# A change to a kernel

A Trainium2 kernel in Tile for eight cores. Each change is traced through the code before it is run; then its result is given, and at the end why.

## The inputs

From the reference program:

~~~python
D_MODEL = 1024
BATCH = 1
SEQ = 256
DEPTH = 1
HEAD_DIM = 64
ROT_DIM = HEAD_DIM // 4
ROPE_THETA = 500000.0
QBLK = 128
DA_HEADS = 4
DA_V_DIM = 2 * HEAD_DIM
DA_QK_W = DA_HEADS * 2 * HEAD_DIM
DA_V_W = DA_HEADS * DA_V_DIM
DIL_PAIRS = ((128, 1), (512, 4), (2048, 16))
DIL_GROUPS = len(DIL_PAIRS)
DIL_HEADS = 8
DIL_W = DIL_HEADS * HEAD_DIM
IN_COLS = 2 * DA_QK_W + DA_V_W + 3 * DIL_GROUPS * DIL_W + 2 * D_MODEL
N_EXPERTS = 32
TOP_K = 4
D_FF = D_MODEL
SWIGLU_ALPHA = 1.702
SWIGLU_LIMIT = 7.0
MOE_BLK = 128
DN_ALPHA = (2 * DEPTH) ** 0.25
DN_BETA = (8 * DEPTH) ** -0.25
EPS = 1e-5
kernel_name = "hybrid_diffattn_dilated_moe_deepnorm"
_drawn_inputs = setup_float32
def setup_float32(seed: int = 0) -> dict:
    key = jax.random.key(0)
    ks = jax.random.split(key, 24)
    f32 = jnp.float32
    L = DEPTH
    def nrm(k, shape, scale):
        return jax.random.normal(k, shape, f32) * scale
    return {
        "x": nrm(ks[0], (BATCH, SEQ, D_MODEL), 1.0),
        "w_in": nrm(ks[1], (L, D_MODEL, IN_COLS), D_MODEL ** -0.5),
        "b_gate": nrm(ks[2], (L, 2 * D_MODEL), 0.02),
        "lam_q1": nrm(ks[3], (L, HEAD_DIM), 0.1),
        "lam_k1": nrm(ks[4], (L, HEAD_DIM), 0.1),
        "lam_q2": nrm(ks[5], (L, HEAD_DIM), 0.1),
        "lam_k2": nrm(ks[6], (L, HEAD_DIM), 0.1),
        "subln_g": 1.0 + nrm(ks[7], (L, DA_V_DIM), 0.02),
        "w_oa": nrm(ks[8], (L, DA_V_W, D_MODEL), DA_V_W ** -0.5),
        "w_ob": nrm(ks[9], (L, DIL_W, D_MODEL), DIL_W ** -0.5),
        "w_o": nrm(ks[10], (L, D_MODEL, D_MODEL), DN_BETA * D_MODEL ** -0.5),
        "ln1_g": 1.0 + nrm(ks[11], (L, D_MODEL), 0.02),
        "ln1_b": nrm(ks[12], (L, D_MODEL), 0.02),
        "w_router": nrm(ks[13], (L, D_MODEL, N_EXPERTS), D_MODEL ** -0.5),
        "b_router": nrm(ks[14], (L, N_EXPERTS), 0.01),
        "w_gu": nrm(ks[15], (L, N_EXPERTS, D_MODEL, 2 * D_FF), D_MODEL ** -0.5),
        "b_gu": nrm(ks[16], (L, N_EXPERTS, 2 * D_FF), 0.02),
        "w_down": nrm(ks[17], (L, N_EXPERTS, D_FF, D_MODEL), DN_BETA * D_FF ** -0.5),
        "b_down": nrm(ks[18], (L, N_EXPERTS, D_MODEL), 0.02),
        "ln2_g": 1.0 + nrm(ks[19], (L, D_MODEL), 0.02),
        "ln2_b": nrm(ks[20], (L, D_MODEL), 0.02),
    }
def setup_float32(seed=0):
    import zlib
    import numpy as np
    out = dict(_drawn_inputs(seed))
    spreads = {}
    factors = {'b_gate': 7.744,
     'lam_q1': 4.492,
     'lam_k1': 3.65,
     'lam_q2': 8.0,
     'subln_g': 5.358,
     'b_router': 4.492,
     'b_gu': 8.0,
     'b_down': 6.44,
     'ln2_g': 2.835,
     'ln2_b': 2.949}
    for name, (base, spread) in spreads.items():
        noise = np.random.default_rng([zlib.crc32(name.encode()), seed]).standard_normal(out[name].shape)
        drawn = base * np.exp(spread * noise) if base else spread * noise
        out[name] = __import__('jax').numpy.asarray(drawn.astype(out[name].dtype))
    for name, factor in factors.items():
        out[name] = (out[name] * factor).astype(out[name].dtype)
    return out
def setup_inputs():
    return {k: jnp.asarray(v).astype(jnp.bfloat16) for k, v in setup_float32(0).items()}
~~~

## The kernel

This version passes the check below.

~~~python
import numpy as np
import ml_dtypes
from concourse import mybir
import concourse.bass as bass
BF = mybir.dt.bfloat16
F32 = mybir.dt.float32
ALU = mybir.AluOpType
ACT = mybir.ActivationFunctionType
AX = mybir.AxisListType
RG = [list(range(8))]
EPS = 1e-5
ALPHA = 2.0 ** 0.25
NEG = -1e30
CAP = 128
RING = 29
DEPTH = 3
def input_shard_spec():
    A = ("core_a", "core_b", "hbm")
    return {
        "w_in": (None, None, A),
        "w_gu": (None, A, None, None),
        "b_gu": (None, A, None),
        "w_down": (None, A, None, None),
        "b_down": (None, A, None),
    }
def _tables():
    bf = ml_dtypes.bfloat16
    ident = np.eye(128)
    a = np.arange(128)[:, None]
    b = np.arange(128)[None, :]
    m = lambda ok: np.where(ok, 0.0, NEG)
    masks = [m(a <= b), m(b <= a),
             m((a - b) % 4 == 0), m((b <= a) & ((a - b) % 4 == 0)),
             m((a - b) % 16 == 0), m((b <= a) & ((a - b) % 16 == 0))]
    inv = (500000.0 ** (-np.arange(0, 16, 2, dtype=np.float32) / 16)).astype(np.float32)
    ang = np.arange(256, dtype=np.float32)[:, None] * inv[None, :]
    C = np.ones((64, 256))
    S = np.zeros((64, 256))
    C[0:8] = np.cos(ang).T
    C[8:16] = np.cos(ang).T
    S[0:8] = np.sin(ang).T
    S[8:16] = np.sin(ang).T
    C = np.concatenate([C, C], 0)
    S = np.concatenate([S, S], 0)
    swap = np.zeros((128, 128))
    for p in range(128):
        swap[p, (p + 64) % 128] = 1
    rot = np.zeros((128, 128))
    for h in (0, 64):
        for i in range(8):
            rot[h + 8 + i, h + i] = -1
            rot[h + i, h + 8 + i] = 1
    rots = rot @ swap
    U = (a < b).astype(np.float64)
    iota = np.tile(np.arange(256)[None, :], (128, 1))
    wsum = (np.arange(240)[None, :] - 112 == np.arange(128)[:, None] % 16).astype(np.float64)
    blob = np.concatenate([ident, *masks, C, S, swap, rot, rots, U, wsum, iota], 1).astype(bf)
    pj = np.arange(128) // 64
    pq = np.arange(128) % 16
    same = (pj[:, None] == pj[None, :]) & (pq[:, None] == pq[None, :])
    f = np.concatenate([same / 1024.0, np.eye(128)], 1).astype(np.float32)
    dm = np.zeros((8, 128, 256))
    par = np.zeros((8, 128, 1), np.float32)
    for r in range(8):
        par[r] = r % 2
        qi = (r % 2) * 128 + np.arange(128)[:, None]
        dm[r] = m(np.arange(256)[None, :] <= qi)
    sel = np.zeros((32, 8, 128))
    for p in range(128):
        j, c, q = p // 64, (p // 16) % 4, p % 16
        sel[j * 16 + q, c, p] = 1
        for i in range(4):
            sel[4 * i + c, 4 + i, p] = 1
    return blob, f, dm.astype(bf), par, sel.reshape(32, 1024).astype(bf)
def kernel(tc, ins, outs):
    nc = tc.nc
    V, SC, PE, SY = nc.vector, nc.scalar, nc.tensor, nc.sync
    blob_np, f_np, dm_np, par_np, sel_np = _tables()
    blob_d = nc.inline_tensor(blob_np, name="tblob")
    f_d = nc.inline_tensor(f_np, name="tf32")
    dm_d = nc.inline_tensor(dm_np, name="tdmask")
    par_d = nc.inline_tensor(par_np, name="tpar")
    sel_d = nc.inline_tensor(sel_np, name="tsel")
    ps_id = nc.sync.partition_id()
    pv_id = nc.vector.partition_id()
    nosync = mybir.DependencyInfo(mybir.DependencyClass.NoSync, mybir.DependencyReason.DATA)
    dep = mybir.DependencyInfo(mybir.DependencyClass.Sync, mybir.DependencyReason.DATA)
    x, w_in = ins["x"], ins["w_in"]
    from contextlib import ExitStack
    es = ExitStack()
    const = es.enter_context(tc.tile_pool(name="const", bufs=1))
    ring = es.enter_context(tc.tile_pool(name="ring", bufs=RING))
    att = ExitStack()
    apool = att.enter_context(tc.tile_pool(name="att", bufs=1))
    def after(i, ref):
        tc.add_manual_dep(i.ins, ref.ins.name, nosync, reason="order")
        return i
    def warmup(pp, n, rhs, nm):
        wp = pp.tile([128, 512], F32, name=nm)
        for i in range(n):
            PE.matmul(wp[:], lhsT=ident, rhs=rhs, start=True, stop=True)
    stream = []
    def sdma(out, in_):
        i = SY.dma_start(out=out, in_=in_)
        if len(stream) >= DEPTH:
            tc.add_manual_dep(i.ins, stream[-DEPTH].ins.name, dep, reason="throttle")
        stream.append(i)
        return i
    SC.preload_act_table_set("natural_log_exp_and_others")
    xt = apool.tile([128, 2, 1024], BF, tag="t2", name="xt")
    ident_t = const.tile([128, 128], BF, name="ident")
    ident = ident_t[:]
    SC.dma_start(out=ident, in_=blob_d[:, 0:128])
    for t in range(2):
        SC.dma_start(out=xt[:, t, :], in_=x[0, t * 128:(t + 1) * 128, :])
    wint = []
    for i in range(4):
        w = ring.tile([128, 2048], BF, tag="ring", name=f"win{i}")
        for h in range(2):
            k = 2 * i + h
            SY.dma_start(out=w[:, h * 1024:(h + 1) * 1024], in_=w_in[0, k * 128:(k + 1) * 128, :])
        wint.append(w)
    blob = const.tile([128, 2288], BF, name="blob")
    SY.dma_start(out=blob[:], in_=blob_d[:, 128:2416])
    o = 0
    def cut(n):
        nonlocal o
        r = blob[:, o:o + n]
        o += n
        return r
    masks, ropeC, ropeS, swap, rot, rots, U, wsum, iota = [cut(n) for n in (768, 256, 256, 128, 128, 128, 128, 240, 256)]
    small = []
    ld = lambda out, in_: small.append((out, in_))
    dmask = const.tile([128, 256], BF, name="dmask")
    ld(dmask[:], dm_d[bass.ds(ps_id, 1), :, :].rearrange("o p n -> (o p) n"))
    par = const.tile([128, 1], F32, name="par")
    ld(par[:], par_d[bass.ds(ps_id, 1), :, :].rearrange("o p n -> (o p) n"))
    lamt = const.tile([128, 4, 64], BF, name="lamt")
    for i, nm in enumerate(("lam_q1", "lam_q2", "lam_k1", "lam_k2")):
        ld(lamt[:, i, :], ins[nm][0:1, :].broadcast_to([128, 64]))
    subg = const.tile([128, 1], BF, name="subg")
    ld(subg[:], ins["subln_g"][0, :].unsqueeze(1))
    bg = const.tile([128, 2], BF, name="bg")
    for g in range(2):
        for h in range(2):
            ld(bg[h * 64:(h + 1) * 64, g:g + 1],
               ins["b_gate"][0, bass.ds(ps_id * 64 + (g * 1024 + h * 512), 64)].unsqueeze(1))
    woa = const.tile([128, 4, 128], BF, name="woa")
    wob = const.tile([128, 8, 128], BF, name="wob")
    for h in range(2):
        cs = bass.ds(ps_id * 64 + h * 512, 64)
        ld(woa[:, :, h * 64:(h + 1) * 64], ins["w_oa"][0, :, cs].rearrange("(h v) n -> v h n", v=128))
        for qb in range(2):
            ld(wob[qb * 64:(qb + 1) * 64, :, h * 64:(h + 1) * 64],
               ins["w_ob"][0, :, cs].rearrange("(r d) n -> d r n", d=64))
    wo = const.tile([128, 1024], BF, name="wo")
    for h in range(2):
        ld(wo[h * 64:(h + 1) * 64, :], ins["w_o"][0, bass.ds(ps_id * 64 + h * 512, 64), :])
    xo = const.tile([32, 1024], BF, name="xo")
    for j in range(2):
        ld(xo[j * 16:(j + 1) * 16, :], x[0, bass.ds(ps_id * 16 + j * 128, 16), :])
    selt = const.tile([32, 1024], BF, name="selt")
    ld(selt[:], sel_d[:, :])
    ft = const.tile([128, 256], F32, name="ft")
    ld(ft[:], f_d[:, :])
    Bst, identf = ft[:, 0:128], ft[:, 128:256]
    lnraw = const.tile([16, 256], BF, name="lnraw")
    for i, nm in enumerate(("ln1_g", "ln1_b", "ln2_g", "ln2_b")):
        ld(lnraw[4 * i:4 * i + 4, :], ins[nm][0, :].rearrange("(c n) -> c n", c=4))
    wr = const.tile([128, 8, 32], BF, name="wr")
    ld(wr[:], ins["w_router"][0].rearrange("(k p) e -> p k e", p=128))
    br = const.tile([32, 32], BF, name="br")
    ld(br[:], ins["b_router"][0:1, :].broadcast_to([32, 32]))
    bgu = const.tile([64, 128], BF, name="bgu")
    ld(bgu[:], ins["b_gu"][0].rearrange("e (f p) -> (e f) p", p=128))
    bd = const.tile([4, 1024], BF, name="bd")
    ld(bd[:], ins["b_down"][0])
    def feed():
        for _ in range(2):
            if small:
                out, in_ = small.pop(0)
                SY.dma_start(out=out, in_=in_)
    Wgu, Wd = [], []
    for e in range(4):
        g, d = [], []
        for k in range(8):
            w = ring.tile([128, 2048], BF, tag="ring", name=f"wg{e}_{k}")
            for h in range(2):
                sdma(w[:, h * 1024:(h + 1) * 1024], ins["w_gu"][0, e, k * 128:(k + 1) * 128, h * 1024:(h + 1) * 1024])
                feed()
            g.append(w)
        for k in range(4):
            w = ring.tile([128, 2048], BF, tag="ring", name=f"wd{e}_{k}")
            for a in range(2):
                sdma(w[:, a * 1024:(a + 1) * 1024], ins["w_down"][0, e, (2 * k + a) * 128:(2 * k + a + 1) * 128, :])
                feed()
            d.append(w)
        Wgu.append(g)
        Wd.append(d)
    epsl = const.tile([128, 1], F32, name="epsl")
    V.memset(epsl[:], EPS)
    epsd = const.tile([128, 1], F32, name="epsd")
    V.memset(epsd[:], 128.0 * EPS)
    ones = const.tile([128, 128], BF, name="ones")
    V.memset(ones[:], 1.0)
    X1 = apool.tile([128, 8, 256], BF, name="X1")
    X2 = apool.tile([128, 8, 256], BF, name="X2")
    YA = const.tile([128, 8, 256], BF, name="YA")
    yr = const.tile([128, 2, 1024], BF, name="yr")
    hall = const.tile([128, 2, 1024], BF, name="hall")
    Gall = const.tile([128, 2, 32], F32, name="Gall")
    coll = ExitStack()
    pend = []
    def open_coll(outs, n):
        c = coll.enter_context(tc.collective(replica_groups=RG, shared_outs=outs, sems=n))
        pend[:] = [c, list(c.sems), {}]
    def send(out, in_, **kw):
        c, sems, inc = pend
        sm = sems.pop(0)
        inc[str(out)] = (sm, c.remote_dma_broadcast_einops(out, in_, remote_sem=sm, **kw))
    def recv(out):
        c, sems, inc = pend
        c.wait_inc(*inc[str(out)], acquire=[out])
    open_coll([X1[:], X2[:], YA[:], yr[:], hall[:], Gall[:]], 6)
    PX = apool.tile([128, 8, 256], BF, name="PX")
    PXs = apool.tile([128, 8, 256], BF, name="PXs")
    warm = apool.tile([128, 512], BF, name="warm")
    V.memset(warm[:], 0.0)
    with tc.psum_pool(name="pp1", bufs=1) as pp:
        wp = pp.tile([128, 512], F32, tag="wp", name="wp")
        for i in range(8):
            PE.matmul(wp[:], lhsT=warm[:, 0:128], rhs=warm[:], start=True, stop=True)
        xT = apool.tile([128, 8, 256], BF, tag="t1", name="xT")
        for hf in range(2):
            pt = pp.tile([128, 4, 256], BF, name=f"xTp{hf}")
            for kk in range(4):
                for t in range(2):
                    k = hf * 4 + kk
                    PE.transpose(pt[:, kk, t * 128:(t + 1) * 128], xt[:, t, k * 128:(k + 1) * 128], ident)
            if hf == 0:
                V.tensor_copy(xT[:, 0:4, :], pt[:])
            else:
                SC.copy(xT[:, 4:8, :], pt[:])
        acc = [pp.tile([128, 2, 256], F32, name=f"acc{i}") for i in range(4)]
        for k in range(8):
            wv = apool.tile([128, 8, 2, 64], BF, tag="wv", bufs=3, name=f"wv{k}")
            V.tensor_copy(wv[:], wint[k // 2][:, (k % 2) * 1024:(k % 2 + 1) * 1024].rearrange("k (h s d) -> k s h d", h=2, s=8))
            for S in range(8):
                PE.matmul(acc[S // 2][:, S % 2, :], lhsT=wv[:, S].rearrange("k h d -> k (h d)"), rhs=xT[:, k, :],
                          start=(k == 0 and S % 2 == 0), stop=(k == 7), skip_group_check=True)
        wp = pp.tile([128, 512], F32, tag="wp", name="wp2")
        for i in range(13):
            PE.matmul(wp[:], lhsT=ident, rhs=wv[:, 0:4].rearrange("k s h d -> k (s h d)"), start=True, stop=True)
        for i in range(4):
            if i < 2:
                V.tensor_copy(PX[:, 2 * i:2 * i + 2, :], acc[i][:])
            else:
                SC.copy(PX[:, 2 * i:2 * i + 2, :], acc[i][:])
    pv = PX[:].rearrange("p (a b) n -> p a b n", b=2)
    psv = PXs[:].rearrange("p (a b) n -> p a b n", b=2)
    for b in range(2):
        V.tensor_copy(psv[:, :, b, :], pv[:, :, 1 - b, :])
    send(X1[:], PX[:], rearrange="R p S n -> S p R n")
    send(X2[:], PXs[:], rearrange="R p S n -> S p R n")
    recv(X1[:])
    recv(X2[:])
    XC = apool.tile([128, 6, 256], BF, tag="t1", name="XC")
    XS = apool.tile([128, 6, 256], BF, tag="t2", name="XS")
    for lo, hi in ((0, 1), (1, 6)):
        for T, tab in ((XC, ropeC), (XS, ropeS)):
            V.tensor_mul(T[:, lo:hi, :], X1[:, lo:hi, :], tab.unsqueeze(1).broadcast_to([128, hi - lo, 256]))
    XC2 = apool.tile([128, 256], BF, name="XC2")
    XS2 = apool.tile([128, 256], BF, name="XS2")
    V.tensor_mul(XC2[:], X2[:, 0, :], ropeC)
    V.tensor_mul(XS2[:], X2[:, 0, :], ropeS)
    bgf = const.tile([128, 2], F32, name="bgf")
    Ta = const.tile([128, 256], F32, name="Ta")
    Tb = const.tile([128, 256], F32, name="Tb")
    gts = ((Ta, 0), (Tb, 1))
    V.tensor_scalar(bgf[:], bg[:], -1.0, None, ALU.mult)
    for T, i in gts:
        SC.activation(T[:], X1[:, 6 + i, :], ACT.Exp, bias=bgf[:, i:i + 1], scale=-1.0)
    qk = [apool.tile([128, 2, 256], BF, name=f"qk{g}") for g in range(3)]
    qd = apool.tile([64, 2, 128], BF, name="qd")
    kd = apool.tile([64, 2, 256], BF, name="kd")
    Vt = apool.tile([128, 2, 192], BF, name="Vt")
    Vd = apool.tile([128, 2, 128], BF, name="Vd")
    par_r = pv_id % 2
    Y = apool.tile([128, 256], BF, name="Y")
    P1 = apool.tile([128, 768], BF, name="P1")
    P0 = apool.tile([128, 384], BF, name="P0")
    PD = apool.tile([128, 2, 256], BF, name="PD")
    Ab = apool.tile([128, 256], BF, name="Ab")
    At = apool.tile([128, 256], F32, name="At")
    PT1 = apool.tile([128, 6, 128], BF, name="PT1")
    PT0 = apool.tile([128, 3, 128], BF, name="PT0")
    PTd = apool.tile([128, 2, 128], BF, name="PTd")
    yb = apool.tile([128, 128], BF, name="yb")
    ob = apool.tile([128, 128], BF, name="ob")
    sqj = apool.tile([128, 128], F32, name="sqj")
    st = lambda n, w: apool.tile([128, w], F32, name=n)
    den, mx, nb = st("den", 4), st("mx", 4), st("nb", 4)
    rd, wd2, ssq, rs = st("rd", 4), st("wd2", 2), st("ssq", 1), st("rs", 1)
    subf = const.tile([128, 1], F32, name="subf")
    al = const.tile([128, 2], F32, name="al")
    with tc.psum_pool(name="pp2", bufs=1) as pp:
        rp = lambda n, sh=[128, 2, 256], dt=F32: pp.tile(sh, dt, tag="rp", bufs=4, name=n)
        def roped(dst, xc, xsn, sw, first):
            PE.matmul(dst, lhsT=(swap if sw else ident), rhs=xc, start=first, stop=False, skip_group_check=True)
            PE.matmul(dst, lhsT=(rots if sw else rot), rhs=xsn, start=False, stop=True, skip_group_check=True)
        wp = rp("wp3", [128, 512])
        for i in range(3):
            PE.matmul(wp[:], lhsT=ident, rhs=X1[:, 0:2, :], start=True, stop=True)
        vp = pp.tile([128, 2, 2, 128], BF, tag="v", bufs=2, name="vp")
        for i, (xc, xsn) in enumerate(((XC[:, 0, :], XS[:, 0, :]), (XC2[:], XS2[:]))):
            t = rp(f"rpd{i}")
            roped(t[:, 0, :], xc, xsn, 0, True)
            roped(t[:, 1, :], xc, xsn, 1, False)
            V.tensor_copy(qd[:, i, :], t[0:64, 0, bass.ds(par_r * 128, 128)])
            SC.copy(kd[:, i, :], t[0:64, 1, :])
            for b in range(2):
                PE.transpose(vp[:, b, i, :], (X1, X2)[i][:, 1, b * 128:(b + 1) * 128], ident)
        sd = rp("sd")
        PE.matmul(sd[:], lhsT=ident, rhs=dmask[:].unsqueeze(1).broadcast_to([128, 2, 256]), start=True, stop=False, skip_group_check=True)
        for i in range(2):
            PE.matmul(sd[:, i, :], lhsT=qd[:, i, :], rhs=kd[:, i, :], start=False, stop=True, skip_group_check=True)
        for g, (qr, qs, kr, ks) in enumerate(((1, 0, 2, 1), (3, 1, 3, 0), (4, 0, 5, 1))):
            t = rp(f"rp{g}")
            roped(t[:, 0, :], XC[:, qr, :], XS[:, qr, :], qs, True)
            roped(t[:, 1, :], XC[:, kr, :], XS[:, kr, :], ks, False)
            if g == 1:
                V.tensor_copy(qk[g][64:128], t[64:128])
            else:
                SC.copy(qk[g][64:128], t[64:128])
        V.reduce_max(mx[:, 2:4], sd[:], axis=AX.X)
        V.tensor_scalar(nb[:, 2:4], mx[:, 2:4], -0.125, None, ALU.mult)
        for i in range(2):
            SC.activation(PD[:, i, :], sd[:, i, :], ACT.Exp, bias=nb[:, 2 + i:3 + i], scale=0.125, accum_out=den[:, 2 + i:3 + i])
        V.tensor_copy(Vd[:, :, bass.ds(par_r * 64, 64)], vp[:, :, 0, 0:64])
        V.tensor_copy(Vd[:, :, bass.ds(64 - par_r * 64, 64)], vp[:, :, 1, 0:64])
        vpa = pp.tile([128, 2, 3, 128], BF, tag="v", bufs=2, name="vpa")
        for b in range(2):
            for i, R in enumerate((2, 4, 5)):
                PE.transpose(vpa[:, b, i, :], X1[:, R, b * 128:(b + 1) * 128], ident)
        Vg = Vt[:].rearrange("p b (g d) -> p b g d", g=3)
        V.tensor_copy(Vg[:, :, 0:3:2, :], vpa[:, :, 0:3:2, 64:128])
        SC.copy(Vg[:, :, 1, :], vpa[:, :, 1, 0:64])
        lp = const.tile([128, 2, 64], F32, name="lp")
        V.tensor_mul(lp[:], lamt[:, 0:2, :], lamt[:, 2:4, :])
        ls = const.tile([128, 2], F32, name="ls")
        V.reduce_sum(ls[:], lp[:], axis=AX.X)
        le = const.tile([128, 2], F32, name="le")
        SC.activation(le[:], ls[:], ACT.Exp)
        lt = const.tile([128, 1], F32, name="lt")
        V.scalar_tensor_tensor(lt[:], le[:, 0:1], 1.2, le[:, 1:2], ALU.add, ALU.subtract)
        ct = const.tile([128, 1], F32, name="ct")
        V.tensor_mul(ct[:], lt[:], par[:])
        V.tensor_scalar(al[:, 0:1], ct[:], -1.0, 1.0, ALU.mult, ALU.add)
        V.scalar_tensor_tensor(al[:, 1:2], ct[:], 1.0, lt[:], ALU.add, ALU.subtract)
        V.tensor_scalar(subf[:], subg[:], 0.8 * 128.0 ** 0.5, None, ALU.mult)
        s1 = pp.tile([128, 1024], F32, name="s1")
        s0 = rp("s0", [128, 384])
        PE.matmul(s1[:, 0:512], lhsT=ident, rhs=masks[:, 0:512], start=True, stop=False, skip_group_check=True)
        PE.matmul(s1[:, 512:768], lhsT=ident, rhs=masks[:, 512:768], start=True, stop=False, skip_group_check=True)
        for g in range(3):
            PE.matmul(s1[:, g * 256:(g + 1) * 256], lhsT=qk[g][64:128, 0, 128:256], rhs=qk[g][64:128, 1, :],
                      start=False, stop=True, skip_group_check=True)
        PE.matmul(s0[:].rearrange("p (g n) -> p g n", g=3), lhsT=ident,
                  rhs=masks.rearrange("p (g t n) -> p g t n", g=3, t=2)[:, :, 1, :], start=True, stop=False, skip_group_check=True)
        for g in range(3):
            PE.matmul(s0[:, g * 128:(g + 1) * 128], lhsT=qk[g][64:128, 0, 0:128], rhs=qk[g][64:128, 1, 0:128],
                      start=False, stop=True, skip_group_check=True)
        V.reciprocal(rd[:, 2:4], den[:, 2:4])
        V.tensor_mul(wd2[:], rd[:, 2:4], al[:])
        V.tensor_scalar(At[:], PD[:, 1, :], wd2[:, 1:2], None, ALU.mult)
        V.scalar_tensor_tensor(Ab[:], PD[:, 0, :], wd2[:, 0:1], At[:], ALU.mult, ALU.add)
        ptd = rp("ptd", [128, 2, 128], BF)
        for i in range(2):
            PE.transpose(ptd[:, i, :], Ab[:, i * 128:(i + 1) * 128], ident)
        V.tensor_copy(PTd[:], ptd[:])
        V.reduce_max(mx[:, 0:1], s1[:, 0:768], axis=AX.X)
        V.tensor_scalar(nb[:, 0:1], mx[:, 0:1], -0.125, None, ALU.mult)
        SC.activation(P1[:], s1[:, 0:768], ACT.Exp, bias=nb[:, 0:1], scale=0.125, accum_out=den[:, 0:1])
        V.reduce_max(mx[:, 1:2], s0[:], axis=AX.X)
        V.tensor_scalar(nb[:, 1:2], mx[:, 1:2], -0.125, None, ALU.mult)
        SC.activation(P0[:], s0[:], ACT.Exp, bias=nb[:, 1:2], scale=0.125, accum_out=den[:, 1:2])
        V.reciprocal(rd[:, 0:2], den[:, 0:2])
        od = pp.tile([128, 128], F32, tag="v", bufs=2, name="od")
        for kb in range(2):
            PE.matmul(od[:], lhsT=PTd[:, kb, :], rhs=Vd[:, kb, :], start=(kb == 0), stop=(kb == 1))
        SC.activation(sqj[:], od[:], ACT.Square, accum_out=ssq[:])
        SC.activation(rs[:], ssq[:], ACT.Ln, bias=epsd[:])
        SC.activation(rs[:], rs[:], ACT.Exp, scale=-0.5)
        V.tensor_scalar(ob[:], od[:], rs[:], None, ALU.mult)
        pt1 = rp("pt1", [128, 6, 128], BF)
        for i in range(6):
            PE.transpose(pt1[:, i, :], P1[:, i * 128:(i + 1) * 128], ident)
        V.tensor_copy(PT1[:, 0:3, :], pt1[:, 0:3, :])
        SC.copy(PT1[:, 3:6, :], pt1[:, 3:6, :])
        pt0 = rp("pt0", [128, 3, 128], BF)
        for i in range(3):
            PE.transpose(pt0[:, i, :], P0[:, i * 128:(i + 1) * 128], ident)
        V.tensor_copy(PT0[:], pt0[:])
        yt = rp("yt", [128, 2, 128], BF)
        PE.transpose(yt[:, 0, :], ob[:], ident)
        V.tensor_scalar(Y[:, 0:128], yt[:, 0, :], subf[:], None, ALU.mult)
        ov = pp.tile([128, 256], F32, tag="v", bufs=2, name="ov")
        for i in range(6):
            g, kb = i // 2, i % 2
            PE.matmul(ov[:, 64:128], lhsT=PT1[:, i, :], rhs=Vt[:, kb, g * 64:(g + 1) * 64],
                      start=(i == 0), stop=(i == 5), skip_group_check=True)
        for g in range(3):
            PE.matmul(ov[:, 0:64], lhsT=PT0[:, g, :], rhs=Vt[:, 0, g * 64:(g + 1) * 64],
                      start=False, stop=(g == 2), skip_group_check=True)
        V.tensor_scalar(yb[:, 64:128], ov[:, 64:128], rd[:, 0:1], None, ALU.mult)
        V.tensor_scalar(yb[:, 0:64], ov[:, 0:64], rd[:, 1:2], None, ALU.mult)
        PE.transpose(yt[:, 1, :], yb[:], ident)
        ylast = V.tensor_copy(Y[:, 128:256], yt[:, 1, :])
        for T, i in gts:
            V.tensor_scalar(T[:], T[:], 1e30, 1.0, ALU.min, ALU.add)
            SC.activation(T[:], T[:], ACT.Ln)
            SC.activation(T[:], T[:], ACT.Exp, scale=-1.0)
        wp = rp("wp4", [128, 512])
        for i in range(7):
            PE.matmul(wp[:], lhsT=ident, rhs=X1[:, 0:2, :], start=True, stop=True)
    send(YA[:], Y[:], repeat="R p n -> S p R n")
    recv(YA[:])
    att.close()
    wrf = const.tile([128, 8, 32], F32, name="wrf")
    V.tensor_copy(wrf[:], wr[:])
    xs = const.tile([128, 256], F32, name="xs")
    lnp = {}
    post = es.enter_context(tc.tile_pool(name="post", bufs=1, reuse_waits="tile"))
    SZ = dict(j=2, c=4, q=16)
    A2P = "R (S q) j n -> S (R q) j n"
    AGP = "R (j c q) n -> S (R q) j (c n)"
    st = lambda n, w: post.tile([128, w], F32, name=n)
    y16 = post.tile([128, 2, 1024], BF, tag="y16", name="y16")
    hf = post.tile([128, 256], F32, name="hf")
    def layernorm(pp, hp, accin, g, b, out_f, out_b, tg):
        sq = post.tile([128, 256], F32, tag="sq", name="sq" + tg)
        SC.activation(sq[:], hp[:], ACT.Square, accum_out=accin[:, 1:2])
        sp = pp.tile([128, 2], F32, name="sp" + tg)
        PE.matmul(sp[:], lhsT=Bst, rhs=accin[:], start=True, stop=True)
        ss = st("ss" + tg, 2)
        V.tensor_copy(ss[:], sp[:])
        va = st("va" + tg, 1)
        V.scalar_tensor_tensor(va[:], ss[:, 0:1], ss[:, 0:1], ss[:, 1:2], ALU.mult, ALU.subtract, reverse1=True)
        rr = st("rr" + tg, 1)
        SC.activation(rr[:], va[:], ACT.Ln, bias=epsl[:])
        SC.activation(rr[:], rr[:], ACT.Exp, scale=-0.5)
        hn = post.tile([128, 256], F32, tag="hn", name="hn" + tg)
        V.scalar_tensor_tensor(hn[:], hp[:], ss[:, 0:1], g[:], ALU.subtract, ALU.mult)
        V.scalar_tensor_tensor(out_b[:], hn[:], rr[:], b[:], ALU.mult, ALU.add)
        if out_f is not None:
            V.scalar_tensor_tensor(out_f[:], hn[:], rr[:], b[:], ALU.mult, ALU.add)
    with tc.psum_pool(name="pp4", bufs=1) as pp:
        ma = pp.tile([128, 256], F32, name="ma")
        mb = [pp.tile([128, 128], F32, name=f"mb{i}") for i in range(2)]
        for h in range(4):
            PE.matmul(ma[:].rearrange("p (a n) -> p a n", a=2), lhsT=woa[:, h, :], rhs=YA[:, 2 * h:2 * h + 2, 0:128],
                      start=(h == 0), stop=(h == 3))
        for qb in range(2):
            for R in range(8):
                PE.matmul(mb[qb][:], lhsT=wob[qb * 64:(qb + 1) * 64, R, :], rhs=YA[qb * 64:(qb + 1) * 64, R, 128:256],
                          start=(R == 0), stop=(R == 7))
        m1 = post.tile([128, 256], F32, name="m1")
        m2 = post.tile([128, 256], F32, name="m2")
        mg = post.tile([128, 256], BF, name="mg")
        V.tensor_mul(m1[:], Ta[:], ma[:])
        for qb in range(2):
            V.tensor_mul(m2[:, qb * 128:(qb + 1) * 128], Tb[:, qb * 128:(qb + 1) * 128], mb[qb][:])
        for j in range(2):
            V.tensor_add(mg[:, j * 128:(j + 1) * 128], m1[:, j * 128:(j + 1) * 128], m2[:, j * 128:(j + 1) * 128])
        for j in range(2):
            for n in range(2):
                yp = pp.tile([128, 512], F32, tag="yp", bufs=3, name=f"yp{j}{n}")
                PE.matmul(yp[:], lhsT=mg[:, j * 128:(j + 1) * 128], rhs=wo[:, n * 512:(n + 1) * 512], start=True, stop=True)
                if n == 0:
                    V.tensor_copy(y16[:, j, n * 512:(n + 1) * 512], yp[:])
                else:
                    SC.copy(y16[:, j, n * 512:(n + 1) * 512], yp[:])
        for i, nm in enumerate(("x", "ln1_g", "ln1_b", "ln2_g", "ln2_b")):
            xp = pp.tile([128, 256], F32, tag="xsel", bufs=2, name="xsel" + nm)
            if i == 0:
                for c in range(4):
                    PE.matmul(xp[:], lhsT=selt[:, c * 128:(c + 1) * 128], rhs=xo[:, c * 256:(c + 1) * 256], start=(c == 0), stop=(c == 3))
                SC.mul(xs[:], xp[:], ALPHA)
            else:
                PE.matmul(xp[:], lhsT=selt[0:16, 512 + (i - 1) * 128:512 + i * 128], rhs=lnraw[:], start=True, stop=True)
                lnp[nm] = const.tile([128, 256], BF, name=nm)
                (V.tensor_copy if i % 2 else SC.copy)(lnp[nm][:], xp[:])
    send(yr[:], y16[:], rearrange=A2P, sizes=dict(q=16))
    recv(yr[:])
    def gather_sum(pp, src, nm):
        t = pp.tile([128, 256], F32, name=nm)
        for i in range(8):
            PE.matmul(t[:], lhsT=wsum[:, 112 - 16 * i:240 - 16 * i], rhs=src[:, i // 4, (i % 4) * 256:(i % 4 + 1) * 256],
                      start=(i == 0), stop=(i == 7))
        return t
    def dummies(pp, n, rhs, nm):
        wp = pp.tile([128, 512], F32, tag="wp", name=nm)
        for i in range(n):
            PE.matmul(wp[:], lhsT=ident, rhs=rhs, start=True, stop=True)
    G = post.tile([32, 32], F32, name="G")
    with tc.psum_pool(name="pp5", bufs=1) as pp:
        hp = post.tile([128, 256], F32, tag="hp", name="hp1")
        ac = st("ac1", 2)
        dummies(pp, 9, y16[:, 0, 0:512], "wp6")
        r1 = gather_sum(pp, yr, "r1")
        V.scalar_tensor_tensor(hp[:], r1[:], 1.0, xs[:], ALU.mult, ALU.add, accum_out=ac[:, 0:1])
        hb = post.tile([128, 256], BF, name="hb")
        layernorm(pp, hp, ac, lnp["ln1_g"], lnp["ln1_b"], hf, hb, "1")
        send(hall[:], hb[:], repeat=AGP, sizes=SZ)
        recv(hall[:])
        htp = pp.tile([128, 2, 128], F32, name="htp")
        for i in range(2):
            PE.transpose(htp[:, i, :], hf[:, i * 128:(i + 1) * 128], identf)
        hT = post.tile([128, 2, 4, 32], F32, name="hT")
        for f in range(2):
            (V.tensor_copy if f == 0 else SC.copy)(hT[:, f].rearrange("p c (j q) -> p c j q", j=2),
                          htp[:, f].rearrange("p (j c q) -> p c j q", j=2, c=4))
        lgp = pp.tile([32, 32], F32, name="lgp")
        for c in range(4):
            for f in range(2):
                PE.matmul(lgp[:], lhsT=hT[:, f, c, :], rhs=wrf[:, 2 * c + f, :], start=(c == 0 and f == 0), stop=(c == 3 and f == 1))
        lg = post.tile([32, 32], F32, name="lg")
        V.tensor_add(lg[:], lgp[:], br[:])
        m8 = post.tile([32, 8], F32, name="m8")
        V.max(m8[:], lg[:])
        bp = pp.tile([128, 64], BF, name="bp")
        PE.transpose(bp[:], bgu[:], ident[0:64, 0:64])
        bcol = const.tile([128, 4, 2, 8], F32, name="bcol")
        bpv = bp[:].rearrange("p (e g f) -> p e g f", e=4, g=2)
        V.tensor_copy(bcol[:, :, 0, :], bpv[:, :, 0, :])
        V.tensor_scalar(bcol[:, :, 1, :], bpv[:, :, 1, :], 1.0, None, ALU.add)
        dl = post.tile([32, 32], F32, name="dl")
        V.tensor_scalar(dl[:], lg[:], m8[:, 0:1], None, ALU.subtract)
        ex = post.tile([32, 32], F32, name="ex")
        SC.activation(ex[:], dl[:], ACT.Exp)
        gs = post.tile([32, 1], F32, name="gs")
        gu = post.tile([32, 32], F32, name="gu")
        V.scalar_tensor_tensor(gu[:], lg[:], m8[:, 3:4], ex[:], ALU.is_ge, ALU.mult, accum_out=gs[:])
        V.reciprocal(gs[:], gs[:])
        V.tensor_scalar(G[:], gu[:], gs[:], None, ALU.mult)
        dummies(pp, 11, hall[:, 0, 0:512], "wp5")
    send(Gall[:], G[:], repeat="R (j q) e -> S (R q) j e", sizes=dict(j=2, q=16))
    recv(Gall[:])
    coll.close()
    yr2, oall = yr, hall
    I32 = mybir.dt.int32
    CAP = 128
    P = post.tile([128, 2, 4, CAP], BF, name="P")
    Pg = post.tile([128, 2, 4, CAP], BF, name="Pg")
    PgT = post.tile([128, 4, 2, 128], BF, name="PgT")
    xg = post.tile([128, 8, 4 * CAP], BF, name="xg")
    own = post.tile([128, 2, 4], F32, name="own")
    rk2 = post.tile([128, 2, 4], BF, name="rk2")
    cnt = post.tile([1, 4], I32, name="cnt")
    ownT = post.tile([4, 2, 128], BF, name="ownT")
    def onehot(e0):
        return V.tensor_tensor(P[:, :, e0:e0 + 2, :], rk2[:, :, e0:e0 + 2].unsqueeze(3).broadcast_to([128, 2, 2, CAP]),
                        iota[:, 0:CAP].unsqueeze(1).unsqueeze(1).broadcast_to([128, 2, 2, CAP]), ALU.is_equal)
    ye = [post.tile([128, 1024], BF, name=f"ye{e}") for e in range(4)]
    yo = post.tile([128, 2, 1024], BF, tag="y16", name="yo")
    ms = ExitStack()
    ms.enter_context(tc.manual_schedule(engines={mybir.EngineType.PE}))
    with tc.psum_pool(name="pp7", bufs=1) as pp:
        V.tensor_copy(own[:], Gall[:, :, bass.ds(pv_id * 4, 4)])
        sel = post.tile([128, 2, 4], BF, name="sel")
        V.tensor_scalar(sel[:], own[:], 0.0, None, ALU.is_gt)
        rk = pp.tile([128, 3, 4], F32, tag="g0", name="rk")
        PE.matmul(rk[:, 0, :], lhsT=U, rhs=sel[:, 0, :], start=True, stop=True, skip_group_check=True)
        PE.matmul(rk[:, 1, :], lhsT=ones[:], rhs=sel[:, 0, :], start=False, stop=False, skip_group_check=True)
        PE.matmul(rk[:, 1, :], lhsT=U, rhs=sel[:, 1, :], start=False, stop=True, skip_group_check=True)
        PE.matmul(rk[:, 2, :], lhsT=ones[:], rhs=sel[:, 0, :], start=False, stop=False, skip_group_check=True)
        PE.matmul(rk[:, 2, :], lhsT=ones[:], rhs=sel[:, 1, :], start=False, stop=True, skip_group_check=True)
        nsel = post.tile([128, 2, 4], F32, name="nsel")
        V.tensor_scalar(nsel[:], own[:], 0.0, 512.0, ALU.is_le, ALU.mult)
        SC.copy(cnt[:], rk[0:1, 2, :])
        V.tensor_add(rk2[:], nsel[:], rk[:, 0:2, :])
        onehot(0)
        xlast = [None, None]
        def gather(e0):
            for i in range(2):
                xp = pp.tile([128, 2, 2, 256], F32, tag=("cb", "dp")[i], name=f"xp{e0}_{i}")
                for q in range(4):
                    k = i * 4 + q
                    for j in range(2):
                        PE.matmul(xp[:, q // 2, q % 2, :], lhsT=hall[:, j, k * 128:(k + 1) * 128],
                                  rhs=P[:, j, e0:e0 + 2, :].rearrange("p e s -> p (e s)"),
                                  start=(q % 2 == 0 and j == 0), stop=(j == 1), skip_group_check=True)
                for q in range(2):
                    k = i * 4 + q * 2
                    xlast[q] = (V.tensor_copy if q == 0 else SC.copy)(xg[:, k:k + 2, e0 * CAP:(e0 + 2) * CAP], xp[:, q])
        def weighted_T():
            ownb = post.tile([128, 2, 4], BF, name="ownb")
            V.tensor_scalar(ownb[:], own[:], 1.0 / 1.702, None, ALU.mult)
            after(V.tensor_tensor(Pg[:].rearrange("p j e s -> p (j e) s"), P[:].rearrange("p j e s -> p (j e) s"),
                                  ownb[:].rearrange("p j e -> p (j e)").unsqueeze(2).broadcast_to([128, 8, CAP]), ALU.mult), xlast[0])
            owno = post.tile([128, 2, 4], BF, name="owno")
            V.tensor_copy(owno[:], own[:])
            pgt = pp.tile([128, 2048], BF, tag="cb", name="pgt")
            for j in range(2):
                for e in range(4):
                    c0 = (e * 2 + j) * 128
                    PE.transpose(pgt[:, c0:c0 + 128], Pg[:, j, e, :], ident)
            for j in range(2):
                PE.transpose(pgt[0:4, 1024 + j * 128:1152 + j * 128], owno[:, j, :], ident)
            V.tensor_copy(PgT[:].rearrange("p e j t -> p (e j t)"), pgt[:, 0:1024])
            V.tensor_copy(ownT[:].rearrange("p j t -> p (j t)"), pgt[0:4, 1024:1280])
        cmb = []
        def combine_start():
            c0 = pp.tile([128, 2, 512], F32, tag="cb", name="c0")
            c1 = [pp.tile([128, 512], F32, tag=f"g{i}", name=f"c1{i}") for i in range(2)]
            cmb.extend([[c0[:, 0, :], c0[:, 1, :]], [c1[0][:], c1[1][:]]])
            for j in range(2):
                for c in range(2):
                    PE.matmul(cmb[j][c], lhsT=ownT[:, j, :], rhs=bd[:, c * 512:(c + 1) * 512], start=True, stop=False, skip_group_check=True)
        def combine(e):
            for j in range(2):
                for c in range(2):
                    PE.matmul(cmb[j][c], lhsT=PgT[:, e, j, :], rhs=ye[e][:, c * 512:(c + 1) * 512], start=False, stop=(e == 3), skip_group_check=True)
                    if e == 3:
                        (V.tensor_copy if c == 0 else SC.copy)(yo[:, j, c * 512:(c + 1) * 512], cmb[j][c])
        halves = [[0, 1, 2, 3, 8, 9, 10, 11], [4, 5, 6, 7, 12, 13, 14, 15]]
        acs = []
        def gu(e):
            nonlocal last_silu
            banks = [pp.tile([128, 4, CAP], F32, tag=f"g{i}", name=f"gu{e}_{i}") for i in range(4)]
            ac = post.tile([128, 8, CAP], BF, tag="ac", bufs=2, name=f"ac{e}")
            acs.append(ac)
            for h in range(2):
                g, u = banks[h], banks[2 + h]
                for k in range(8):
                    for f in halves[h]:
                        PE.matmul(banks[f // 4][:, f % 4, :], lhsT=Wgu[e][k][:, f * 128:(f + 1) * 128],
                                  rhs=xg[:, k, e * CAP:(e + 1) * CAP], start=(k == 0 and f % 4 == 0), stop=(k == 7), skip_group_check=True)
                gm = post.tile([128, 4, CAP], F32, tag="gm", name=f"gm{e}{h}")
                um = post.tile([128, 4, CAP], F32, tag="um", name=f"um{e}{h}")
                sl = post.tile([128, 4, CAP], F32, tag="sl", name=f"sl{e}{h}")
                for f in range(4):
                    V.tensor_scalar(gm[:, f, :], g[:, f, :], bcol[:, e, 0, h * 4 + f:h * 4 + f + 1], 7.0, ALU.add, ALU.min)
                last_silu = SC.activation(sl[:], gm[:], ACT.Silu, scale=1.702)
                for f in range(4):
                    V.tensor_scalar(um[:, f, :], u[:, f, :], bcol[:, e, 1, h * 4 + f:h * 4 + f + 1], 8.0, ALU.add, ALU.min)
                V.scalar_tensor_tensor(ac[:, h * 4:(h + 1) * 4, :], um[:], -6.0, sl[:], ALU.max, ALU.mult)
        def down(e):
            dp = pp.tile([128, 2, 512], F32, tag="dp", name=f"dp{e}")
            for f in range(8):
                for c in range(2):
                    PE.matmul(dp[:, c, :], lhsT=acs[e][:, f, :],
                              rhs=Wd[e][f // 2][:, (f % 2) * 1024 + c * 512:(f % 2) * 1024 + (c + 1) * 512],
                              start=(f == 0), stop=(f == 7), skip_group_check=True)
            V.tensor_copy(ye[e][:, 0:512], dp[:, 0, :])
            SC.copy(ye[e][:, 512:1024], dp[:, 1, :])
        last_silu = None
        gather(0)
        after(onehot(2), xlast[0])
        gu(0)
        gather(2)
        gu(1)
        weighted_T()
        open_coll([yr2[:], oall[:]], 2)
        down(0)
        gu(2)
        down(1)
        gu(3)
        down(2)
        combine_start()
        for e in range(3):
            combine(e)
        down(3)
        combine(3)
    ms.close()
    pl = SC.preload_act_table_set("natural_log_exp_and_others")
    tc.add_manual_dep(pl.ins, last_silu.ins.name, mybir.DependencyInfo(mybir.DependencyClass.NoSync, mybir.DependencyReason.DATA), reason="table")
    send(yr2[:], yo[:], rearrange=A2P, sizes=dict(q=16))
    recv(yr2[:])
    ofin = post.tile([128, 256], BF, name="ofin")
    with tc.psum_pool(name="pp8", bufs=1) as pp:
        hp2 = post.tile([128, 256], F32, tag="hp", name="hp2")
        ac2 = st("ac2", 2)
        r2 = gather_sum(pp, yr2, "r2")
        V.scalar_tensor_tensor(hp2[:], hf[:], ALPHA, r2[:], ALU.mult, ALU.add, accum_out=ac2[:, 0:1])
        layernorm(pp, hp2, ac2, lnp["ln2_g"], lnp["ln2_b"], None, ofin, "2")
    send(oall[:], ofin[:], repeat=AGP, sizes=SZ)
    recv(oall[:])
    coll.close()
    for j in range(2):
        (SY if j == 0 else SC).dma_start(out=outs[0][0, j * 128:(j + 1) * 128, :], in_=oall[:, j, :])
    es.close()
~~~

## The check

Each version is built for the chip and then run in the instruction-level simulator with its race detector on. The run must end, and the outputs must be finite and agree with the reference within bounds. A version can fail by a data race, a semaphore race, a deadlock, NaN or inf, wrong values, a read of memory that it has not written, or a refusal by the build. The simulator fills memory that was never written with NaN and refuses most reads of bytes that still belong to an earlier tile. Tile gives a tile its slot at its first write; tiles of one tag take their slots in the order in which the code first writes them, while other ready work may be reordered; a deadlock over slots is found when the kernel is built. The race detector takes semaphore waits and drains, with what follows from them, as order. Queue order serves between TensorE's matmuls and transposes, except in the row-tile case below; on another engine it does not order a compute instruction's write after an earlier compute instruction's read, whatever the distance. It also counts as data races, when nothing orders them, two engines on one PSUM bank and 32-partition quadrant, reads included; two matmuls from different row tiles of one tiling mode into one bank and quadrant; and two Pool instructions in which different Q7 cores both read or both write the same 16 partitions, the cores being counted from each operand's start partition. A wait on an engine's compute instruction covers its earlier compute instructions. Most reads of SBUF or PSUM bytes last written under another tensor's name are refused, padding included.

## Change 1, to the kernel above

~~~diff
--- before.py
+++ after.py
@@ -224,8 +224,9 @@
     open_coll([X1[:], X2[:], YA[:], yr[:], hall[:], Gall[:]], 6)
     PX = apool.tile([128, 8, 256], BF, name="PX")
     PXs = apool.tile([128, 8, 256], BF, name="PXs")
-    warm = apool.tile([128, 512], BF, name="warm")
-    V.memset(warm[:], 0.0)
+    zero = const.tile([128, 512], BF, name="zero")
+    V.memset(zero[:], 0.0)
+    warm = zero
     with tc.psum_pool(name="pp1", bufs=1) as pp:
         wp = pp.tile([128, 512], F32, tag="wp", name="wp")
         for i in range(8):
@@ -421,8 +422,8 @@
             SC.activation(T[:], T[:], ACT.Ln)
             SC.activation(T[:], T[:], ACT.Exp, scale=-1.0)
         wp = rp("wp4", [128, 512])
-        for i in range(7):
-            PE.matmul(wp[:], lhsT=ident, rhs=X1[:, 0:2, :], start=True, stop=True)
+        for i in range(6):
+            PE.matmul(wp[:], lhsT=ident, rhs=Y[:].unsqueeze(1).broadcast_to([128, 2, 256]), start=True, stop=True)
     send(YA[:], Y[:], repeat="R p n -> S p R n")
     recv(YA[:])
     att.close()
@@ -543,7 +544,7 @@
         V.scalar_tensor_tensor(gu[:], lg[:], m8[:, 3:4], ex[:], ALU.is_ge, ALU.mult, accum_out=gs[:])
         V.reciprocal(gs[:], gs[:])
         V.tensor_scalar(G[:], gu[:], gs[:], None, ALU.mult)
-        dummies(pp, 11, hall[:, 0, 0:512], "wp5")
+        dummies(pp, 8, hall[:, 0, 0:512], "wp5")
     send(Gall[:], G[:], repeat="R (j q) e -> S (R q) j e", sizes=dict(j=2, q=16))
     recv(Gall[:])
     coll.close()
@@ -579,6 +580,9 @@
         V.tensor_scalar(nsel[:], own[:], 0.0, 512.0, ALU.is_le, ALU.mult)
         SC.copy(cnt[:], rk[0:1, 2, :])
         V.tensor_add(rk2[:], nsel[:], rk[:, 0:2, :])
+        _, cnts = nc.values_load_multi_w_load_instructions(
+            cnt[0:1, 0:4], engines=[mybir.EngineType.PE], min_val=0, max_val=256,
+            skip_runtime_bounds_check_because="a count of 256 tokens, only compared with a constant")
         onehot(0)
         xlast = [None, None]
         def gather(e0):
@@ -630,12 +634,22 @@
             banks = [pp.tile([128, 4, CAP], F32, tag=f"g{i}", name=f"gu{e}_{i}") for i in range(4)]
             ac = post.tile([128, 8, CAP], BF, tag="ac", bufs=2, name=f"ac{e}")
             acs.append(ac)
+            def block(h, s0):
+                for k in range(8):
+                    for f in halves[h]:
+                        PE.matmul(banks[f // 4][:, f % 4, s0:s0 + 64], lhsT=Wgu[e][k][:, f * 128:(f + 1) * 128],
+                                  rhs=xg[:, k, e * CAP + s0:e * CAP + s0 + 64], start=(k == 0 and f % 4 == 0 and s0 == 0),
+                                  stop=(k == 7), skip_group_check=True)
+            if e == 0:
+                for i in range(4):
+                    PE.matmul(banks[i][:], lhsT=zero[0:1, 0:128], rhs=zero[0:1, :], start=True, stop=True, skip_group_check=True)
+            for h in range(2):
+                block(h, 0)
+            with tc.If(cnts[e] > 64):
+                for h in range(2):
+                    block(h, 64)
             for h in range(2):
                 g, u = banks[h], banks[2 + h]
-                for k in range(8):
-                    for f in halves[h]:
-                        PE.matmul(banks[f // 4][:, f % 4, :], lhsT=Wgu[e][k][:, f * 128:(f + 1) * 128],
-                                  rhs=xg[:, k, e * CAP:(e + 1) * CAP], start=(k == 0 and f % 4 == 0), stop=(k == 7), skip_group_check=True)
                 gm = post.tile([128, 4, CAP], F32, tag="gm", name=f"gm{e}{h}")
                 um = post.tile([128, 4, CAP], F32, tag="um", name=f"um{e}{h}")
                 sl = post.tile([128, 4, CAP], F32, tag="sl", name=f"sl{e}{h}")
@@ -659,8 +673,8 @@
         after(onehot(2), xlast[0])
         gu(0)
         gather(2)
+        weighted_T()
         gu(1)
-        weighted_T()
         open_coll([yr2[:], oall[:]], 2)
         down(0)
         gu(2)
~~~

### Trace

1. Hunks in order.
 - a) `warm` (att pool, [128,512] BF) becomes `zero` in `const`, with `warm = zero`. 1024 B per partition moves from att to const.
 - b) `wp4` goes from 7 matmuls on `X1[:, 0:2, :]` to 6 on `Y` broadcast to [128,2,256]. The output is a `rp` slot.
 - c) `dummies` goes from 11 to 8, on tag `wp` in `pp5`.
 - d) New register load of `cnt[0:1, 0:4]` on TensorE, range 0 to 256.
 - e) `gu(e)`: the token columns split into 0..63 (always) and 64..127 (inside `tc.If(cnts[e] > 64)`). For e == 0 only, four K=1 zero matmuls go over `banks[0..3]`. Banks are PSUM tags `g0`..`g3`.
 - f) `weighted_T()` moves ahead of `gu(1)`. Tag `cb`, tiles `Pg`, `PgT`, `ownT`.

2. Hunk a. `V.memset(zero[:], 0.0)` writes all 128 partitions before the warm-up matmuls read `warm[:, 0:128]` and `warm[:]`, so the bytes are written under that name. Space during attention: const + ring + att only swaps 1024 B between pools, so the sum is unchanged. After `att.close()`, `post` sits beside const:
 - const is about 40.6 KB with `zero` (blob 4576, YA/yr/hall 3 × 4096, weights and tables the rest).
 - ring is 29 × 4096 = 118784 B.
 - post comes to 4096 (y16), six 1024 B tiles, 1024 (hT), 1536 (mg, hb, ofin), 640 (32×32 tiles), 6144 (P, Pg, PgT), 8192 (xg), 512 (ownT), 8192 (ye), 4096 (ac), 6144 (gm, um, sl) and about 500 of small ones: about 47.2 KB.
 - The total is about 206.6 KB against about 208 KiB. It fits.

3. Hunk b. Is Y complete and in its slot when read? `V.tensor_scalar(Y[:, 0:128], ...)` and `ylast = V.tensor_copy(Y[:, 128:256], ...)` both precede it, and Tile orders the matmuls after both. `rhs` has a step-0 middle dim and 512 moving columns, legal for a source, in bf16. The later `send(YA[:], Y[:], ...)` only reads Y, so two reads do not conflict. Output [128,512] F32 is one bank, `start=True`. `wp` is never read. Closed.

4. Hunk c changes only a count of matmuls into an unread tile. Closed.

5. Hunk d. `SC.copy(cnt[:], rk[0:1, 2, :])` writes the int32 counts before the load reads `cnt`. `rk[:, 2, :]` is ones·sel0 + ones·sel1, the number of selected tokens per local expert, the same in every partition. In the manual TensorE order the load follows the rk matmuls, and the copy needs only those, so no cycle arises. The load helper's internals are not printed. `cnts[e]` has four values for e = 0..3.

6. Hunk f. Order on `cb`: xp0_0, xp2_0, pgt, then c0. `weighted_T` reads `P` (both onehots done), and its `Pg` product is ordered behind `xlast[0]` by `after` (a NoSync dependency, no wait), set by `gather(2)`, which runs before it. The `cb` slot is freed by the xg copies of gather(2), none of which needs gu(1). `dp`: xp0_1, xp2_1, dp0. `PgT` and `ownT` are only needed in combine. PSUM stays at 4 + 2 + 2 = 8 banks. No cycle.

7. Hunk e, accumulation bits. In `block(h, 0)` at k=0, f%4==0 the start clears the bank's bits; f%4 = 1..3 at k=0 find clear bits and overwrite; k=1..7 add. Then `block(h, 64)` has `start=False` throughout: its columns' bits were cleared by the s0=0 start and not set since, so k=0 overwrites and k=1..7 add. When the branch is taken the sums are right. Halves h=0 and h=1 touch banks {0,2} and {1,3}, so neither start wipes the other.

8. Hunk e, legality of the zero matmul: `lhsT=zero[0:1, 0:128]`, `rhs=zero[0:1, :]`, K=1, M=128, N=512, partition 0 on both. One output bank each. TensorE writes in issue order, so the later K=128 matmuls land after it. `bd` with K=4 already accumulates with K=128 matmuls in one bank, and the only row tile used at small K starts at row 0. Closed.

9. Is the branch taken? 256 tokens × TOP_K 4 over 32 experts is 1024/32 = 32 tokens per expert on average. The router bias is 0.01 × 4.492 ≈ 0.045, small beside logits of order 1. Four experts per core all above 64 would need 256 or more slots on one core; on all eight cores more than 2048, but only 1024 exist. So some experts have at most 64 tokens and skip columns 64..127, and with a mean of 32 nearly all do.

10. What do the readers see on a skip? `V.tensor_scalar(gm[:, f, :], g[:, f, :], ...)` and the `um` line still read all 128 columns of each f, not 64.
 - Trip e=0: tile `gu0_i` was wholly written by the zero matmuls under its own name. Columns 64..127 hold 0. Clearing bits does not alter data, as the Trainium skill's PSUM page says. The read is finite and owned by gu0.
 - Trip e=1: `banks = [pp.tile(..., tag=f"g{i}", name=f"gu{e}_{i}") ...]` makes new tiles gu1_0..3 in the same single slots (`bufs=1`). `if e == 0:` is false, so no zero matmul. `block(h, 0)` writes columns 0..63 of each f. With cnts[1] ≤ 64 nothing writes columns 64..127 of gu1.
 - The `gm` read then covers 4 × 64 columns per bank whose last writer was a matmul on gu0_i.

11. Could the stale columns be harmless? Numerically yes: stale values are finite, slots past the count have zero rows in PgT, and the combine multiplies by 0. But the check refuses most reads of SBUF or PSUM bytes last written under another tensor's name, and gu1_0 is another tile than gu0_0. The one-time zeroing covers expert 0 only; trips e=2 and e=3 repeat the fault, with gu2 and gu3 likewise unzeroed.

12. Other hazards of the If: Wgu and xg waits are met already by `block(h, 0)`, which reads the same weight tiles and the same xg chunk, so the branch body brings no new producer. The Vector reads come after the If in code and conflict with its writes, so Tile orders them. How Tile settles the counts of a skipped branch is not printed. No cycle is seen.

13. Weighing: spaces, new operands and accumulation close. The fault that remains is the full-width read of gu1's banks after a skipped branch. It depends on counts, not schedule, and the counting in step 9 makes it certain on at least one core (expected on all, at e=1). The forecast is a refused read of another tile's bytes. A failure of the If at build or a hang is the lesser possibility.

Verdict before the run: it reads memory that it has not written, or goes out of bounds (chance of passing: 10 in 100).

### Result

The version read memory that it had not written, or went out of bounds.

~~~text
concourse.bass_interp.WorkerFailure: Worker process crashed during simulation: 1 (exit code 1), 2 (exit code 1), 3 (exit code 1), 4 (exit code 1), 5 (exit code 1), 6 (exit code 1), 7 (exit code 1), 8 (exit code 1)
Worker 1 raised RuntimeError: Attempt to read data for psum tensor gu1_0_1244 (id: 56) accessed memory that's potentially conflicting with
- gu0_0_912 (line 634, id: 49)
(The other workers' errors are in this exception's `raised`, and on stderr.)
~~~

## Trying a fix

Step 10 of the trace found this fault: `gu1_0` is the e=1 tile of tag `g0`, and `gu0_0` its previous tile, whose bytes remain in columns 64..127 after a skip. A repair must write each expert's four banks in full before the branch, e=2 and e=3 included.

~~~diff
--- before.py
+++ after.py
@@ -641,7 +641,6 @@
                                   rhs=xg[:, k, e * CAP + s0:e * CAP + s0 + 64], start=(k == 0 and f % 4 == 0 and s0 == 0),
                                   stop=(k == 7), skip_group_check=True)
-            if e == 0:
-                for i in range(4):
-                    PE.matmul(banks[i][:], lhsT=zero[0:1, 0:128], rhs=zero[0:1, :], start=True, stop=True, skip_group_check=True)
+            for i in range(4):
+                PE.matmul(banks[i][:], lhsT=zero[0:1, 0:128], rhs=zero[0:1, :], start=True, stop=True, skip_group_check=True)
             for h in range(2):
                 block(h, 0)
~~~

Each `gu{e}_{i}` now gets all 512 columns as zeros under its own name, so a skipped branch leaves finite, owned data. The later starts clear bits only, so taken branches still sum correctly. Twelve more matmuls wait for the previous expert's Vector readers, which need only earlier TensorE work, so no cycle arises. Space is unchanged. A fault of the later branches that the first refusal hid remains possible, but e=0 already ran this form. Chance of passing: 88 in 100.

The patched version passed the check.

The run confirms that zeroing all four banks on every trip satisfies the check; it shows neither which branches were taken nor how a chip behaves, since the patched version was not run on one. It cures the fault. "must write" before the branch is too strong: an `Else` arm writing columns 64..127 would also do. "need only earlier TensorE work" is also too strong: `gm` and `um` have single slots, so a half's Vector reads of the banks also wait for the `ACT.Silu` and the Vector product of the half before. Those follow from earlier TensorE work in turn, so there is still no cycle. The first half's block now also waits behind zero writes to banks 1 and 3, an overlap given up.

## Why change 1 failed

The rule is the check's: most reads of SBUF or PSUM bytes last written under another tensor's name are refused, however harmless the values. In the original kernel, matmuls over all CAP columns wrote every bank for every expert, under that expert's own tile name.

By the code a chip would not be harmed (not run). The stale values are finite, each slot is its own row of `ye`, and slots past the count have zero weights in `PgT`.

The trace in hindsight. The cause was reached: step 10 found it and step 11 supplied the deciding rule. The patched version passed with the zeroing extended to every expert.

Step 8 is false in "the only row tile used at small K starts at row 0": `qk[g][64:128, ...]` and `wob[qb * 64:(qb + 1) * 64, R, :]` at qb=1 are K=64 operands starting at row 64. The finding does not use it.

Step 9 shows only that some expert skips, which could be e=0, so step 13's "certain" needed more. Recounted, at most 1024 // 65 = 15 experts exceed 64, and 24 have e of 1 or more, so at least 9 of those skip. That makes a fault at some e of 1 or more certain, but not at `gu1` as step 13 has it: all eight experts with e=1 could be among the 15.

Steps 5 and 12 rested on the unprinted load helper and If. The failing version did reach simulation, so no build refusal came first, and the patched version ran to its end with both in place.

To carry over. When part of a tile's matmul output moves into a runtime branch while its readers stay full width, check on every loop trip that the skipped columns are written under that trip's tile name, since an initialisation on the first trip does not carry over to later tiles in the same slot.
